# A change to a kernel

A Trainium2 kernel in Tile. Each change is traced through the code before it is run; then its result is given, and at the end why.

## The inputs

From the reference program:

~~~python
D_MODEL = 1024
BATCH = 1
SEQ = 256
DEPTH = 2
HEAD_DIM = 64
A_HEADS = 8
IDX_HEADS = 4
IDX_DIM = 64
TOPK_MAX = 256
B_HEADS = 4
B_VDIM = 2 * HEAD_DIM
D_A = A_HEADS * HEAD_DIM
D_B = B_HEADS * B_VDIM
FFN_HIDDEN = -(-8 * D_MODEL // (3 * 256)) * 256
ROPE_THETA = 10000.0
EPS = 1e-6
DENSE_Q_BLOCK = 128
SPARSE_Q_BLOCK = 32
POS_OFFSET_MAX = 4096
IN_WIDTHS = (D_A, D_A, D_A,
             IDX_HEADS * IDX_DIM, IDX_DIM, IDX_HEADS,
             B_HEADS * 2 * HEAD_DIM, B_HEADS * 2 * HEAD_DIM, D_B,
             2 * D_MODEL)
D_IN = sum(IN_WIDTHS)
kernel_name = "hybrid_dsa_diffattn_gated_swiglu"
_drawn_inputs = setup_inputs
def setup_inputs(seed: int = 0) -> dict:
    key = jax.random.key(seed)
    ks = jax.random.split(key, 20)
    f32 = jnp.float32
    def dense(k, shape, fan_in):
        return jax.random.normal(k, shape, f32) * (fan_in ** -0.5)
    def gain(k, shape):
        return 1.0 + 0.02 * jax.random.normal(k, shape, f32)
    x = jax.random.normal(ks[0], (BATCH, SEQ, D_MODEL), f32)
    offset = jax.random.randint(ks[1], (BATCH, 1), 0, POS_OFFSET_MAX, dtype=jnp.int32)
    positions = (offset + jnp.arange(SEQ, dtype=jnp.int32)[None, :]).astype(jnp.int32)
    return {
        "x": x,
        "positions": positions,
        "attn_norm": gain(ks[2], (DEPTH, D_MODEL)),
        "w_in": dense(ks[3], (DEPTH, D_MODEL, D_IN), D_MODEL),
        "gate_bias": 0.1 * jax.random.normal(ks[4], (DEPTH, 2 * D_MODEL), f32),
        "a_q_norm": gain(ks[5], (DEPTH, HEAD_DIM)),
        "a_k_norm": gain(ks[6], (DEPTH, HEAD_DIM)),
        "idx_k_norm": gain(ks[7], (DEPTH, IDX_DIM)),
        "b_q_norm": gain(ks[8], (DEPTH, HEAD_DIM)),
        "b_k_norm": gain(ks[9], (DEPTH, HEAD_DIM)),
        "diff_lambda": 0.1 * jax.random.normal(ks[10], (DEPTH, 4, HEAD_DIM), f32),
        "b_subln": gain(ks[11], (DEPTH, B_VDIM)),
        "w_up_a": dense(ks[12], (DEPTH, D_A, D_MODEL), D_A),
        "w_up_b": dense(ks[13], (DEPTH, D_B, D_MODEL), D_B),
        "w_out": dense(ks[14], (DEPTH, D_MODEL, D_MODEL), D_MODEL),
        "ffn_norm": gain(ks[15], (DEPTH, D_MODEL)),
        "w_ffn_in": dense(ks[16], (DEPTH, D_MODEL, 2 * FFN_HIDDEN), D_MODEL),
        "w_ffn_out": dense(ks[17], (DEPTH, FFN_HIDDEN, D_MODEL), FFN_HIDDEN),
    }
def setup_inputs(seed=0):
    import zlib
    import numpy as np
    out = dict(_drawn_inputs(seed))
    spreads = {}
    factors = {'a_q_norm': 8.0,
     'a_k_norm': 8.0,
     'idx_k_norm': 3.534,
     'b_q_norm': 3.821,
     'b_k_norm': 3.76,
     'b_subln': 3.839}
    for name, (base, spread) in spreads.items():
        noise = np.random.default_rng([zlib.crc32(name.encode()), seed]).standard_normal(out[name].shape)
        drawn = base * np.exp(spread * noise) if base else spread * noise
        out[name] = __import__('jax').numpy.asarray(drawn.astype(out[name].dtype))
    for name, factor in factors.items():
        out[name] = (out[name] * factor).astype(out[name].dtype)
    return out
~~~

## The kernel

This version passes the check below. Parts that the changes do not touch are left out, as marked.

~~~python
import math
from contextlib import ExitStack
import numpy as np
import concourse.bass as bass
import concourse.tile as tile
from concourse import mybir
from concourse._compat import with_exitstack
F32 = mybir.dt.float32
F32R = mybir.dt.float32r
I32 = mybir.dt.int32
AF = mybir.ActivationFunctionType
ALU = mybir.AluOpType
AX = mybir.AxisListType
PSUM = bass.MemoryType.PSUM
P = 128
S = 256
D = 1024
DEPTH = 2
NT = S // P
FF = 2816
NFO = FF // 256
TAIL = 2
EPS = 1e-6
TOPK = S // 4
NEG = -1.0e30
MARK = -3.0e38
CUT = -1.0e37
A_Q, A_K, A_V = 0, 512, 1024
IDX = 1536
IDXW = 256 + 64 + 4
B_Q, B_K, B_V = IDX + IDXW, IDX + IDXW + 512, IDX + IDXW + 1024
GATE = IDX + IDXW + 1536
CONST = P + 8 + NT + 32
LAM_INIT = [0.8 - 0.6 * math.exp(-0.3 * l) for l in range(DEPTH)]
KIND = {"aq": 0, "ak": 1, "ik": 2, "bq": 3, "bk": 4}
RING = 4
RAWS = 4
T2K = 17
STEPS_A = (4, 6, 7, 10, 12, 13)
STEPS_B = (2, 3, 4, 6, 7, 8)
A_AT, B_AT = (1, 8), (1, 3)
QK_T, IX_T, SC_AT = 4, 4, 1
TOP_AT = (1, 4)
MT_AT, FI_AT = 3, 3
QUAD_AT = (2, 2)
WO = ((0, 0, 0), (0, 1, 0), (0, 0, 1), (1, 0, 0), (1, 1, 0), (0, 1, 1), (1, 0, 1), (1, 1, 1))
FFN = (("D", 2), ("Q", 3), ("D", 5), ("Q", 6), ("D", 8), ("Q", 9))
LOOK = 4
ADDED = ("q3", "q5", "q7", "q9")
PRODUCTS = ("11", "21", "fo", "T2", "T3", "T1", "fo", "T4", "22")
LOADED = {"11": "11", "T1": "12", "21": "21", "22": "22"}
FRONT = ("gA0", "ix")
BLOCKS = ("ak", "aq", "av", "bk", "gA1", "bq", "bv", "gB0", "uA", "gB1", "uB")
def unit_order():
    o = []
    def blk(n):
        o.extend([(n, 0), (n, 1)])
# ... lines 58 to 63 left out
    for kind, s in FFN:
# ... lines 65 to 69 left out
ORDER = unit_order()
PACKED = [(u[0], LOADED[u[1]]) if u[0][0] == "q" else u for u in ORDER
          if u[0] != "ix" and (u[0][0] != "q" or u[1] in LOADED)]
@with_exitstack
def tile_trunk(ctx, tc, x, wpk, widx, gnorm, gbias, gqk, dlam, subln, const, out):
    nc = tc.nc
    cp = ctx.enter_context(tc.tile_pool(name="cp", bufs=1))
    wp = ctx.enter_context(tc.tile_pool(name="wp", bufs=1))
    pp = ctx.enter_context(tc.tile_pool(name="pp", bufs=1))
    tp = ctx.enter_context(tc.tile_pool(name="tp", bufs=2))
    sp = ctx.enter_context(tc.tile_pool(name="sp", bufs=6))
    ps = ctx.enter_context(tc.tile_pool(name="ps", bufs=4, space=PSUM))
    def small(w, name, tag=None, bufs=6):
        return sp.tile([P, w], F32, name=name, tag=tag or f"s{w}", bufs=bufs)
    def t2k(shape, name, dt=F32):
        return tp.tile(shape, dt, name=name, tag="t2k", bufs=T2K)
    def b8(shape, name, dt=F32):
        return pp.tile(shape, dt, name=name, tag="b8", bufs=5)
    def bank(name):
        return ps.tile([P, 512], F32, name=name, tag="ps", bufs=8)
    seq, uidx, where = [], {}, {}
# ... lines 91 to 98 left out
    held, ready, split = {}, [], [0]
    def raw_of(u):
        if u not in held:
            src, w = where[u]
            name = "raw" + "".join(str(a) for a in u)
            if u[2] == "22":
                raw = pp.tile([P, 2048], F32, name=name, tag="yT", bufs=1)
            else:
                raw = wp.tile([P, 2048], F32, name=name, tag="raw", bufs=RAWS)[:, :2 * w]
            for j in range(2):
                nc.sync.dma_start(raw[:, j * w:j * w + w], src[j])
            held[u] = raw
        return held[u]
    def new_ready(i):
        assert len(ready) == i
        ready.append([wp.tile([P, 2048], F32R, name=f"w{h}{i}", tag="w" + h, bufs=RING) for h in "hl"])
        return ready[i]
    def split_half(parts=1, between=None):
        n = split[0]
        split[0] += 1
        i, j = divmod(n, 2)
        hi, lo = ready[i] if j else new_ready(i)
        raw = raw_of(seq[i])
        w = raw.shape[-1] // 2
        m = w // parts
        for k in range(parts):
            c = slice(j * w + k * m, j * w + (k + 1) * m)
            nc.scalar.activation(hi[:, c], raw[:, c], AF.Copy)
            nc.vector.tensor_tensor(lo[:, c], raw[:, c], hi[:, c].bitcast(F32), ALU.subtract)
            if k == 0 and between:
                between()
    def ensure(k):
        while split[0] < 2 * min(k + 1, len(seq)):
            split_half()
    stage = {}
    diffs = {}
    def more(to, l, name, x):
        src, w = where[l, name, x]
        for j in range(2):
            nc.gpsimd.dma_start(to[:, j * w:j * w + w], src[j], accum_op=ALU.add)
    def sums(n):
        l, name, i = seq[n]
        D = diffs.setdefault((l, name), {})
        def B(x):
            return raw_of((l, name, x))
# ... lines 144 to 157 left out
    def high(n):
        u = seq[n]
        raw = diffs[u[:2]][u[2]] if str(u[2])[0] == "T" else raw_of(u)
        hi = new_ready(n)[0]
        m = 1 if u[1][0] == "q" and u[2][0] == "T" else 2
        w = 2048 // m
        for k in range(m):
            nc.scalar.activation(hi[:, k * w:k * w + w], raw[:, k * w:k * w + w], AF.Copy)
        stage["raw", n] = raw
    def low(n):
        nc.vector.tensor_tensor(ready[n][1], stage.pop(("raw", n)), ready[n][0].bitcast(F32), ALU.subtract)
        split[0] += 2
    def staged(k, end):
        for fn, m in ((high, k), (low, k - 1), (sums, k + 1)):
            n = max(stage.get(fn, 0), split[0] // 2)
            while n <= min(m, end):
                fn(n)
                n += 1
            stage[fn] = n
    def unit(l, name, i, kc, w):
        u = uidx[(l, name, i)]
        ensure(u)
        return [a[:, :kc * w].rearrange("p (a b) -> p a b", a=kc) for a in ready[u]]
    clock = {"q": 0, "n": 0}
    pend = []
    def later(d, fn):
        clock["n"] += 1
        pend.append((clock["q"] + d, clock["n"], fn))
    def tick():
        clock["q"] += 1
        while True:
            due = sorted([p for p in pend if p[0] <= clock["q"]], key=lambda p: p[:2])
            if not due:
                return
            pend.remove(due[0])
            due[0][2]()
    def thread(steps, start):
        for i, s in steps:
            later(start + i, s)
    def mm3(acc, stat, mov, first, last, more=False):
        (sh, sl), (mh, ml) = stat, mov
        nc.tensor.matmul(acc, lhsT=sh, rhs=mh, start=first, stop=False, skip_group_check=more)
        nc.tensor.matmul(acc, lhsT=sh, rhs=ml, start=False, stop=False, skip_group_check=more)
        nc.tensor.matmul(acc, lhsT=sl, rhs=mh, start=False, stop=last, skip_group_check=more)
    def tok(xT, kc, t):
        return [a[:, kc, t * P:(t + 1) * P] for a in xT]
    def transposes(b, src, chunks):
        for j, c in enumerate(chunks):
            nc.tensor.transpose(b[:, j * P:(j + 1) * P], src[:, c * P:(c + 1) * P], ident)
    xs = [cp.tile([P, D], F32, name=f"x{t}") for t in range(NT)]
    cst = cp.tile([P, CONST + 2 * P], F32, name="cst")
    ident, gcol, posi, ivf = [cst[:, a:b] for a, b in ((0, P), (P, P + 8), (P + 8, P + 8 + NT), (P + 8 + NT, CONST))]
    cb = cst[:, CONST:]
    mhalf = cp.tile([P, 8], F32, name="mhalf")
    nc.gpsimd.memset(mhalf, -0.5)
    def load_x(t, c):
        cs = slice(512 * c, 512 * c + 512)
        nc.sync.dma_start(xs[t][:, cs], x[0, t * P:(t + 1) * P, cs])
    def row(src, r, c, name):
        a = t2k([P, 512], name)
        nc.sync.dma_start(a, src[r:r + 1, 512 * c:512 * c + 512].to_broadcast([P, 512]))
        return a
    def gain_row(r, name):
        return [row(gnorm, r, c, f"{name}{c}") for c in range(2)]
    junk = cp.tile([P, D], F32, name="junk")
    def rsqrt(dst, mean, more=None):
        if more is None:
            nc.gpsimd.tensor_scalar(dst, mean, EPS, None, ALU.add)
        else:
            nc.gpsimd.tensor_scalar(dst, mean, more, EPS, ALU.add, ALU.add)
        nc.gpsimd.tensor_tensor(dst, dst, mhalf[:, :dst.shape[-1]], ALU.pow)
    def hilo(dh, dl_, src):
        nc.scalar.activation(dh, src, AF.Copy)
        nc.vector.tensor_tensor(dl_, src, dh.bitcast(F32), ALU.subtract)
    def heads(v, n):
        return v.rearrange("p (h d) -> p h d", h=n)
    def halves(v):
        return v.rearrange("p h (two d) -> p h two d", two=2)
    def new_norm(name, g):
        return {"h": {}, "g": g, "name": name, "ss": {},
                "T": (b8([P, 8, S], name + "Th", F32R), b8([P, 8, S], name + "Tl", F32R))}
    def norm_half(N, t, c):
        if t not in N["ss"]:
            N["ss"][t] = small(2, f"{N['name']}ss{t}")
        cs = slice(512 * c, 512 * c + 512)
        nc.scalar.activation(junk[:, :512], xs[t][:, cs], AF.Square, scale=1.0 / 32, accum_out=N["ss"][t][:, c:c + 1])
    rows = {}
    def row_factors(N, t):
        rows[t] = N["r", t], small(1, f"{N['name']}e{t}", "e", 4)
        nc.gpsimd.tensor_scalar(rows[t][1], N["r", t], 0.125, None, ALU.mult)
    def norm_sum(N, t):
        N["r", t] = r = small(1, f"{N['name']}r{t}")
        ss = N["ss"][t]
        rsqrt(r, ss[:, 0:1], ss[:, 1:2])
    def norm_scale(N, t):
        r = N["r", t]
        for c in range(2):
            cs = slice(512 * c, 512 * c + 512)
            N["h"][t, c] = t2k([P, 512], f"{N['name']}h{t}{c}")
            nc.vector.scalar_tensor_tensor(N["h"][t, c], xs[t][:, cs], r, N["g"][c], ALU.mult, ALU.mult)
    def gain_only(N, t, c):
        cs = slice(512 * c, 512 * c + 512)
        N["h"][t, c] = t2k([P, 512], f"{N['name']}h{t}{c}")
        nc.vector.tensor_tensor(N["h"][t, c], xs[t][:, cs], N["g"][c], ALU.mult)
    def norm_T(N, t, *gs):
        banks = []
        for g in gs or range(2):
            b = bank(f"{N['name']}T{t}{g}")
            transposes(b, N["h"][t, g], range(4))
            hilo(*[a[:, 4 * g:4 * g + 4, t * P:(t + 1) * P] for a in N["T"]], heads(b, 4))
            banks.append(b)
        return banks
    def keep_quarters(N, banks):
        N["f"] = [t2k([P, 512], f"{N['name']}f{g}") for g in range(2)]
        for f, b in zip(N["f"], banks):
            nc.scalar.activation(f, b, AF.Copy)
    def quarter_sums(N, banks):
        name = N["name"]
        f1, f2 = N["f"]
        tiles = [b8([P, 4, 4, P], f"{name}S{h}", F32R) for h in "hl"]
        N["S"] = [[a[:, i] for a in tiles] for i in range(4)]
        s1, s2, s3, s4 = [t2k([P, 512], f"{name}s{i}") for i in range(4)]
        nc.scalar.activation(s4, banks[1], AF.Copy)
        nc.vector.tensor_tensor(s1, s4, banks[0], ALU.subtract)
        nc.vector.tensor_tensor(s3, f1, banks[0], ALU.subtract)
        nc.vector.scalar_tensor_tensor(s2, s1, -1.0, f1, ALU.mult, ALU.subtract)
        nc.vector.scalar_tensor_tensor(s4, f2, -1.0, s2, ALU.mult, ALU.subtract)
        for i, v in ((0, s1), (3, s4), (1, s2), (2, s3)):
            hilo(*N["S"][i], heads(v, 4))
    def consts_in(l):
        gq = t2k([P, 512], f"gq{l}")[:, :320].rearrange("p (a b) -> p a b", a=5)
        nc.sync.dma_start(gq, gqk[l:l + 1, :].to_broadcast([P, 320]).rearrange("p (a b) -> p a b", a=5))
        sb = cp.tile([P, 1], F32, name=f"sb{l}")
        nc.sync.dma_start(sb, subln[l:l + 1, :].rearrange("o p -> p o"))
        dl = t2k([P, 512], f"dl{l}")
        nc.sync.dma_start(dl[:, :256], dlam[l:l + 1, :].to_broadcast([P, 256]))
        return gq, dl, sb
    early = ctx.enter_context(ExitStack())
    early.enter_context(tc.manual_schedule(engines={mybir.EngineType.DVE, mybir.EngineType.Activation}))
    nc.scalar.dma_start(cst[:, :CONST], const[:, :CONST])
    load_x(0, 0)
    raw_of(seq[0])
    load_x(1, 0)
    load_x(0, 1)
# ... lines 302 to 310 left out
    for _ in range(3):
        nc.tensor.matmul(warm[:, :256], lhsT=idle[:, :P], rhs=idle[:, :256], start=True, stop=True)
    NA = new_norm("a0", None)
# ... lines 314 to 317 left out
    MAGIC = 12582912.0
    posf = cp.tile([P, NT], F32, name="posf")
    pl = cp.tile([P, NT, 2, 64], F32, name="plain")
# ... lines 321 to 326 left out
        av, kv, rv = [a.rearrange("p (t two d) -> p two t d", t=NT, two=2) for a in (ang, k, r)]
# ... lines 328 to 330 left out
        for j, turn in ((0, 0.25), (1, 0.0)):
# ... lines 332 to 340 left out
    def sines(r):
        nc.scalar.activation(pl[:, :, :, 32:], r.rearrange("p (t two d) -> p t two d", t=NT, two=2), AF.Sin)
        nc.gpsimd.tensor_copy(pl[:, :, 0, :32], pl[:, :, 0, 32:])
        nc.gpsimd.tensor_scalar(pl[:, :, 1, :32], pl[:, :, 1, 32:], -1.0, None, ALU.mult)
    turns = angles()
    def layer_consts(l, gq, dl, sb):
        nc.gpsimd.tensor_scalar(sb, sb, 1.0 - LAM_INIT[l], None, ALU.mult)
        tabs = []
        for t in range(NT):
            cg = pp.tile([P, 5, 64], F32, name=f"cg{l}{t}", tag=f"cg{t}")
            sg = pp.tile([P, 5, 64], F32, name=f"sg{l}{t}", tag=f"sg{t}")
            nc.gpsimd.tensor_tensor(cg, gq, plain[t][:, 0:1, :].to_broadcast([P, 5, 64]), ALU.mult)
            gv = gq.rearrange("p a (two d) -> p a two d", two=2)
            for half in range(2):
                nc.gpsimd.tensor_tensor(
                    sg[:, :, 32 * half:32 * half + 32], gv[:, :, 1 - half, :],
                    plain[t][:, 1:2, 32 * half:32 * half + 32].to_broadcast([P, 5, 32]), ALU.mult)
            tabs.append((cg, sg))
        dv = dl[:, :256].rearrange("p (a two d) -> p a two d", a=2, two=2)
        pr = heads(dl[:, 256:384], 2)
        nc.vector.tensor_tensor(pr, dv[:, :, 0, :], dv[:, :, 1, :], ALU.mult)
        e2 = cp.tile([P, 2], F32, name=f"e2{l}")
        nc.vector.tensor_reduce(e2, pr, AX.X, ALU.add)
        nlam = cp.tile([P, 1], F32, name=f"nlam{l}")
        def lam():
            tc.keep_in_program_order(nc.scalar.activation(e2, e2, AF.Exp))
            nc.vector.tensor_tensor(nlam, e2[:, 1:2], e2[:, 0:1], ALU.subtract)
            nc.vector.tensor_scalar(nlam, nlam, -LAM_INIT[l], None, ALU.add)
        return tabs, sb, nlam, lam
    lays = [None, None]
    def rope(dst, src, cg, sg, n, name):
        b = t2k([P, 512], name + "b")[:, :n * 64]
        nc.vector.tensor_tensor(dst, src, cg[:, None, :].to_broadcast([P, n, 64]), ALU.mult)
        nc.vector.tensor_tensor(halves(heads(b, n)), halves(src)[:, :, ::-1, :],
                                halves(sg[:, None, :].to_broadcast([P, n, 64])), ALU.mult)
        nc.vector.tensor_tensor(dst, dst, heads(b, n), ALU.add)
    def qk_finish(acc, l, t, kind, dst, rq=None):
        name = f"{kind}{l}{t}"
        cg, sg = lays[l][0][t]
        i = KIND[kind]
        r = small(8, name + "r") if rq is None else rq
        rt, r8 = rows[t]
        for h in range(8):
            nc.scalar.activation(junk[:, 64 * h:64 * h + 64], acc[:, 64 * h:64 * h + 64], AF.Square, scale=r8,
                                 accum_out=r[:, h:h + 1])
        rsqrt(r, r)
        if rq is None:
            nc.vector.tensor_scalar(r, r, rt, None, ALU.mult)
            src = t2k([P, 512], name + "xn")
            nc.vector.tensor_tensor(heads(src, 8), heads(acc, 8), r[:, :, None].to_broadcast([P, 8, 64]), ALU.mult)
        else:
            src = acc
            nc.vector.tensor_scalar(r, r, rt, 0.125, ALU.mult, ALU.mult)
        q = t2k([P, 512], name + "q")
        rope(heads(q, 8), heads(src, 8), cg[:, i, :], sg[:, i, :], 8, name)
        def fin():
            b = bank(name + "T")
            transposes(b, q, range(4))
            nc.scalar.activation(dst(), heads(b, 4), AF.Copy)
        later(QK_T, fin)
    def idx_finish(acc, l, t, I):
        name = f"ix{l}{t}"
        cg, sg = lays[l][0][t]
        iw = I["iw"][t]
        rt, r8 = rows[t]
        nc.vector.tensor_scalar(iw, acc[:, 320:324], rt, rt, ALU.mult, ALU.mult)
        r = small(1, name + "r")
        nc.scalar.activation(junk[:, :64], acc[:, 256:320], AF.Square, scale=r8, accum_out=r)
        rsqrt(r, r)
        q = t2k([P, 512], name + "q")
        rope(heads(q[:, :256], 4), heads(acc[:, :256], 4), plain[t][:, 0, :], plain[t][:, 1, :], 4, name)
        kn = q[:, 384:448]
        nc.vector.tensor_scalar(kn, acc[:, 256:320], r, rt, ALU.mult, ALU.mult)
        rope(heads(q[:, 256:320], 1), heads(kn, 1), cg[:, 2, :], sg[:, 2, :], 1, name + "k")
        nc.vector.tensor_copy(q[:, 320:384], q[:, 256:320])
        def fin():
            b = bank(name + "T")
            transposes(b, q, range(3))
            nc.scalar.activation(I["iqT"][t], heads(b[:, :256], 2), AF.Copy)
            nc.scalar.activation(I["ikT"][:, t * P:(t + 1) * P], b[:, 256:384], AF.Copy)
            later(SC_AT, lambda: indexer(l, t, I))
        later(IX_T, fin)
    def indexer(l, t, I):
        K = (t + 1) * P
        o = S - K
        name = f"sc{l}{t}"
        iqT, ikT, iw, nb = I["iqT"][t], I["ikT"], I["iw"][t], I["nb"][t]
        w = nb[:, :K]
        d = [bank(f"{name}d{j}") for j in range(2)]
        for pr in range(2):
            for j in range(2):
                nc.tensor.matmul(d[j][:, pr * S:pr * S + K], lhsT=iqT[64 * j:64 * j + 64, pr, :],
                                 rhs=ikT[64 * j:64 * j + 64, :K], start=True, stop=True)
        for j in range(2):
            rd = t2k([P, 512], f"{name}r{j}")
            dv = heads(d[j], 2)[:, :, :K]
            rv = heads(rd, 2)[:, :, :K]
            nc.scalar.activation(rv, dv, AF.Relu, scale=0.0625)
            for pr in range(2):
                prev = cb[:, o:o + K] if pr == 0 and j == 0 else w
                nc.vector.scalar_tensor_tensor(w, rv[:, pr, :], iw[:, 2 * pr + j:2 * pr + j + 1], prev,
                                               ALU.mult, ALU.add)
        def topk():
            for _ in range(TOPK // 8):
                m8 = small(8, name + "m8", "m8", 2)
                nc.vector.max(m8, w)
                nc.vector.match_replace(w, m8, w, MARK)
            nc.vector.tensor_scalar(w, w, CUT, NEG, ALU.is_gt, ALU.mult)
            if t == 0:
                nc.vector.tensor_tensor(w, w, cb[:, o:o + K], ALU.min)
        later(TOP_AT[t], topk)
    def qk(st, name, qT, kT, c, K):
        st["d"] = [bank(f"{name}l{j}") for j in range(2)]
        for i in range(2):
            for j in range(2):
                nc.tensor.matmul(st["d"][j][:, i * S:i * S + K], lhsT=qT[64 * j:64 * j + 64, c + i, :],
                                 rhs=kT[64 * j:64 * j + 64, c + i, :K], start=True, stop=True)
    def exps(st, name, c, K, bias, s, rq):
        i = c % 2
        m = t2k([P, 512], name + "m")
        mx = small(2, name + "x", "mx")
        for j in range(2):
            nc.vector.tensor_tensor_reduce(m[:, j * S:j * S + K], st["d"][j][:, i * S:i * S + K], bias, 1.0, MARK,
                                           ALU.add, ALU.max, accum_out=mx[:, j:j + 1])
        r = rq[:, 2 * c:2 * c + 2]
        nc.vector.scalar_tensor_tensor(mx, mx, -1.0, r, ALU.mult, ALU.mult)
        for j in range(2):
            nc.scalar.activation(m[:, j * S:j * S + K], m[:, j * S:j * S + K], AF.Exp, bias=mx[:, j:j + 1],
                                 scale=r[:, j:j + 1], accum_out=s[:, j:j + 1])
        return m
    def pair_steps(STEPS, st, first, exp_fn, T_fn, pv_fn, fin):
        return [
            (0, lambda: (first(), st["qk"](0), exp_fn(0), exp_fn(1))),
            (STEPS[0], lambda: T_fn(0)),
            (STEPS[1], lambda: (T_fn(1), pv_fn(0))),
            (STEPS[2], lambda: (st["qk"](2), exp_fn(2), exp_fn(3), pv_fn(1))),
            (STEPS[3], lambda: T_fn(2)),
            (STEPS[4], lambda: (T_fn(3), pv_fn(2))),
            (STEPS[5], lambda: (pv_fn(3), fin())),
        ]
    def attn_a(l, t, q, kT, v, nb, yT, rq):
        K = (t + 1) * P
        n = t + 1
        st = {"e": {}, "eT": {}}
        def first():
            st["pv"] = bank(f"Apv{l}{t}")
            st["s"] = small(8, f"As{l}{t}", "As", 2)
        st["qk"] = lambda c: qk(st, f"A{l}{t}{c}", q[t], kT, c, K)
        def exp_fn(c):
            st["e"][c] = exps(st, f"A{l}{t}{c}", c, K, nb[:, :K], st["s"][:, 2 * c:2 * c + 2], rq)
        def T_fn(c):
            b = bank(f"A{l}{t}{c}T")
            e = st["e"].pop(c)
            for j in range(2):
                for k in range(n):
                    nc.tensor.transpose(b[:, (n * j + k) * P:(n * j + k + 1) * P],
                                        e[:, j * S + k * P:j * S + k * P + P], ident)
            eT = t2k([P, 512], f"A{l}{t}{c}eT")
            nc.scalar.activation(eT[:, :2 * K], b[:, :2 * K], AF.Copy)
            st["eT"][c] = eT
        def pv_fn(c):
            eT = st["eT"].pop(c)
            for j in range(2):
                h = 2 * c + j
                for k in range(n):
                    nc.tensor.matmul(st["pv"][:, 64 * h:64 * h + 64],
                                     lhsT=eT[:, (n * j + k) * P:(n * j + k + 1) * P],
                                     rhs=v[:, k, 64 * h:64 * h + 64], start=(k == 0), stop=(k == n - 1))
        def fin():
            r = small(8, f"Ar{l}{t}")
            nc.vector.reciprocal(r, st["s"])
            y = t2k([P, 512], f"Ay{l}{t}")
            nc.vector.tensor_tensor(heads(y, 8), heads(st["pv"], 8), r[:, :, None].to_broadcast([P, 8, 64]), ALU.mult)
            def yt():
                b = bank(f"AyT{l}{t}")
                transposes(b, y, range(4))
                hilo(*[a[:, :, t * P:(t + 1) * P] for a in yT], heads(b, 4))
            later(2, yt)
        return pair_steps(STEPS_A, st, first, exp_fn, T_fn, pv_fn, fin)
    def attn_b(l, t, q, kT, v, yT, rq):
        K = (t + 1) * P
        n = t + 1
        o = S - K
        st = {"e": {}, "eT": {}}
        _, sb, nlam, _ = lays[l]
        def first():
            st["pv"] = bank(f"Bpv{l}{t}")
            st["s"] = small(8, f"Bs{l}{t}", "As", 2)
            st["r"] = small(8, f"Br{l}{t}", "Br", 2)
        st["qk"] = lambda c: qk(st, f"B{l}{t}{c}", q[t], kT, c, K)
        def exp_fn(h):
            name = f"B{l}{t}{h}"
            s = st["s"][:, 2 * h:2 * h + 2]
            r = st["r"][:, 2 * h:2 * h + 2]
            e = exps(st, name, h, K, cb[:, o:o + K], s, rq)
            nc.vector.reciprocal(r, s)
            cf = small(1, name + "c", "cf")
            nc.vector.scalar_tensor_tensor(cf, r[:, 1:2], nlam, s[:, 0:1], ALU.mult, ALU.mult)
            nc.vector.scalar_tensor_tensor(e[:, :K], e[:, S:S + K], cf, e[:, :K], ALU.mult, ALU.add)
            st["e"][h] = e
        def T_fn(h):
            b = bank(f"B{l}{t}{h}T")
            transposes(b, st["e"].pop(h), range(n))
            eT = t2k([P, 512], f"B{l}{t}{h}eT")
            nc.scalar.activation(eT[:, :K], b[:, :K], AF.Copy)
            st["eT"][h] = eT
        def pv_fn(h):
            eT = st["eT"].pop(h)
            for k in range(n):
                nc.tensor.matmul(st["pv"][:, P * h:P * h + P], lhsT=eT[:, k * P:(k + 1) * P],
                                 rhs=v[:, k, P * h:P * h + P], start=(k == 0), stop=(k == n - 1))
        def fin():
            name = f"Bf{l}{t}"
            ss = small(4, name + "ss")
            for h in range(4):
                nc.scalar.activation(junk[:, P * h:P * h + P], st["pv"][:, P * h:P * h + P], AF.Square,
                                     accum_out=ss[:, h:h + 1])
            r1 = st["r"].rearrange("p (h c) -> p h c", c=2)[:, :, 0]
            w = small(4, name + "w")
            nc.vector.scalar_tensor_tensor(w, ss, 1.0 / P, r1, ALU.mult, ALU.mult)
            nc.vector.tensor_tensor(w, w, r1, ALU.mult)
            rsqrt(w, w)
            nc.vector.tensor_tensor(w, w, r1, ALU.mult)
            y = t2k([P, 512], name + "y")
            nc.vector.tensor_tensor(heads(y, 4), heads(st["pv"], 4), w[:, :, None].to_broadcast([P, 4, P]), ALU.mult)
            def yt():
                b = bank(name + "T")
                transposes(b, y, range(4))
                yh, yl = [a[:, :, t * P:(t + 1) * P] for a in yT]
                nc.scalar.activation(yh, heads(b, 4), AF.Copy, scale=sb)
                nc.vector.scalar_tensor_tensor(yl, heads(b, 4), sb, yh.bitcast(F32), ALU.mult, ALU.subtract)
            later(3, yt)
        return pair_steps(STEPS_B, st, first, exp_fn, T_fn, pv_fn, fin)
    def by_tok(acc, xT, t, W, k0, nk, first, last):
        for kc in range(nk):
            mm3(acc, tok(xT, k0 + kc, t), [a[:, kc, :] for a in W], first and kc == 0, last and kc == nk - 1)
    def tok_block(l, name, xT, t, evac, ncol=512, mid=None):
        acc = bank(f"{name}{l}{t}")
        for half in range(2):
            by_tok(acc[:, :ncol], xT, t, unit(l, name, half, 4, ncol), 4 * half, 4, half == 0, half == 1)
            if half == 1:
                evac(acc)
            if ncol == 512 or half == 1:
                tick()
            if half == 0 and mid:
                mid()
    def first_block(name, xT, evacs):
        acc = [bank(f"{name}0{t}") for t in range(NT)]
        def part(half, t, k0=0, nk=4):
            W = [heads(a, 4)[:, k0:k0 + nk] for a in ready[half]]
            first, last = half == 0 and k0 == 0, half == 1 and k0 + nk == 4
            by_tok(acc[t], xT, t, W, 4 * half + k0, nk, first, last)
            if last:
                evacs[t](acc[t])
            if k0 + nk == 4:
                tick()
        def trans(t, g):
            b = [bank(f"a0T{t}{g}{i}") for i in range(2)]
            for c in range(4):
                transposes(b[c % 2][:, c // 2 * P:], xs[t], [4 * g + c])
            return t, g, b
        def chunk(d, c):
            t, g, b = d
            hi, lo = [a[:, 4 * g + c, t * P:(t + 1) * P] for a in NA["T"]]
            b, gain = b[c % 2][:, c // 2 * P:c // 2 * P + P], gcol[:, 4 * g + c:4 * g + c + 1]
            nc.scalar.activation(hi, b, AF.Copy, scale=gain)
            nc.vector.scalar_tensor_tensor(lo, b, gain, hi.bitcast(F32), ALU.mult, ALU.subtract)
        def halves_with(d):
            chunk(d, 0)
            split_half(parts=2, between=lambda: chunk(d, 1))
            chunk(d, 2)
            split_half(parts=2, between=lambda: chunk(d, 3))
        def squares(t):
            NA["ss"][t] = small(2, f"a0ss{t}")
            nc.scalar.activation(junk, xs[t], AF.Square, scale=1.0 / 32, accum_out=NA["ss"][t][:, :1])
            NA["r", t] = small(1, f"a0r{t}")
            rsqrt(NA["r", t], NA["ss"][t][:, :1])
            row_factors(NA, t)
        def chunks(d):
            for c in range(4):
                chunk(d, c)
# ... lines 622 to 632 left out
        for _ in range(2):
# ... lines 634 to 636 left out
        for _ in range(2):
            split_half()
        lays[0] = layer_consts(0, *C0)
        early.close()
        part(1, 0, 2, 2)
        part(1, 1)
    def ups(l, g, yT, evac):
        for t in range(NT):
            for c in range(2):
                acc = bank(f"{g}{l}{c}{t}")
                by_tok(acc, yT, t, unit(l, g, c, 4, 512), 0, 4, True, True)
                evac(c, t, acc)
                tick()
    for l in range(DEPTH):
        xT = NA["T"]
        I = {"iqT": [pp.tile([P, 2, P], F32, name=f"iqT{l}{t}", tag=f"iqT{t}") for t in range(NT)],
             "ikT": pp.tile([P, S], F32, name=f"ikT{l}", tag="ikT"),
             "iw": [cp.tile([P, 4], F32, name=f"iw{l}{t}") for t in range(NT)],
             "nb": [pp.tile([P, S], F32, name=f"nb{l}{t}", tag=f"nb{t}") for t in range(NT)]}
        KV = [b8([P, 2, 1024], f"KV{i}{l}") for i in range(2)]
        K8 = [a[:, 0].rearrange("p (c k) -> p c k", c=4) for a in KV]
        V8 = [a[:, 1].rearrange("p (t d) -> p t d", t=NT) for a in KV]
        Q = {"aq": {}, "bq": {}}
        def q_dst(kind, t):
            def f():
                Q[kind][t] = t2k([P, 4, P], f"{kind}T{l}{t}")
                return Q[kind][t]
            return f
        def k_dst(i, t):
            return lambda: K8[i][:, :, t * P:(t + 1) * P]
        def k_fin(kind, i, t):
            return lambda acc: qk_finish(acc, l, t, kind, k_dst(i, t))
        RQ = {(kind, t): cp.tile([P, 8], F32, name=f"rq{kind}{l}{t}") for kind in ("aq", "bq") for t in range(NT)}
        def q_fin(kind, t):
            return lambda acc: qk_finish(acc, l, t, kind, q_dst(kind, t), RQ[kind, t])
        def v_fin(i, t):
            return lambda acc: nc.scalar.activation(V8[i][:, t, :], acc, AF.Copy, scale=rows[t][0])
        gA, gB, yA, yB, mT = [], [], [], [], []
        cols = [slice(512 * c, 512 * c + 512) for c in range(2)]
        def y_tiles(n):
            both = pp.tile([P, 2, 4, S], F32R, name=f"{n}{l}", tag="yT", bufs=1)
            return [both[:, i] for i in range(2)]
        def up_a(c, t, acc):
            nc.vector.tensor_tensor(gA[0][:, t, cols[c]], acc, gA[0][:, t, cols[c]], ALU.mult)
        def up_b(c, t, acc):
            m = t2k([P, 512], f"m{l}{c}{t}")
            nc.vector.tensor_tensor(m, acc, gB[0][:, t, cols[c]], ALU.mult)
            nc.vector.tensor_tensor(m, m, gA[0][:, t, cols[c]], ALU.add)
            def fin():
                b = bank(f"mT{l}{c}{t}")
                transposes(b, m, range(4))
                hilo(*[a[:, 4 * c:4 * c + 4, t * P:(t + 1) * P] for a in mT], heads(b, 4))
            later(MT_AT, fin)
        gb = {}
        def g_fin(g, c, t):
            G = gA if g == "gA" else gB
            if not G:
                G.append(b8([P, NT, D], f"{g}{l}"))
            if t == 0:
                gb[g, c] = row(gbias, l, 2 * (g == "gB") + c, f"{g}{l}{c}b")
            def f(acc):
                nc.vector.scalar_tensor_tensor(G[0][:, t, cols[c]], acc, rows[t][0], gb[g, c], ALU.mult, ALU.add)
                if c == 1 and t == 1:
                    nc.scalar.activation(G[0], G[0], AF.Sigmoid)
            return f
        fins = {"ix": lambda t: lambda acc: idx_finish(acc, l, t, I),
                "ak": lambda t: k_fin("ak", 0, t), "bk": lambda t: k_fin("bk", 1, t),
                "aq": lambda t: q_fin("aq", t), "bq": lambda t: q_fin("bq", t),
                "av": lambda t: v_fin(0, t), "bv": lambda t: v_fin(1, t)}
        def block(name, t, mid=None):
            fin = g_fin(name[:2], int(name[2]), t) if name[0] == "g" else fins[name](t)
            tok_block(l, name, xT, t, fin, IDXW if name == "ix" else 512, mid)
            if name == "av" and t == 0:
                yA.extend(y_tiles("yA"))
                for i in range(NT):
                    thread(attn_a(l, i, Q["aq"], K8[0], V8[0], I["nb"][i], yA, RQ["aq", i]), A_AT[i])
            if name == "bv" and t == 0:
                lays[l][3]()
                for i in range(NT):
                    thread(attn_b(l, i, Q["bq"], K8[1], V8[1], yB, RQ["bq", i]), B_AT[i])
# ... lines 717 to 735 left out
        NF = new_norm(f"f{l}", gain_row(DEPTH + l, f"gf{l}"))
        wacc = {}
        for n, (c, k, t) in enumerate(WO):
            if n == 7:
                keep_quarters(NF, norm_T(NF, 0))
            if k == 0:
                wacc[c, t] = bank(f"wo{l}{c}{t}")
            by_tok(wacc[c, t], mT, t, unit(l, "wo", 2 * c + k, 4, 512), 4 * k, 4, k == 0, k == 1)
            if k == 1:
                cs = slice(512 * c, 512 * c + 512)
                nc.vector.tensor_tensor(xs[t][:, cs], xs[t][:, cs], wacc[c, t], ALU.add)
                norm_half(NF, t, c)
                if c == 1:
                    norm_sum(NF, t)
                    norm_scale(NF, t)
            tick()
        fT = NF["T"]
        aT = {}
        if l + 1 < DEPTH:
# ... lines 755 to 770 left out
        def fi_fin(s, t, acc):
            g = t2k([P, 512], f"sg{l}{s}{t}")
            nc.scalar.activation(g[:, :S], acc[:, :S], AF.Silu)
            nc.vector.tensor_tensor(g[:, S:], g[:, :S], acc[:, S:], ALU.mult)
            later(FI_AT, lambda: hidden_T(s, t, g, range(2, 4)))
        last = l + 1 == DEPTH
        def fo_part(s, t, c, a=0, b=512):
            W = unit(l, "fo", s, 2, D)
# ... lines 779 to 786 left out
            if end:
                cs = slice(512 * c + a, 512 * c + b)
                nc.vector.tensor_tensor(xs[t][:, cs], xs[t][:, cs], facc[t, c][:, a:b], ALU.add)
        def slab(s, t, mid=None):
            tok_block(l, f"fi{s}", fT, t, lambda acc: fi_fin(s, t, acc), mid=mid)
        fo_next = [0]
        def ahead(name, i):
            staged(uidx[l, name, i] + LOOK, uidx[l, "fo", NFO - 1])
        def fo_all():
            s = fo_next[0]
            fo_next[0] += 1
            for t in range(NT):
                for c in range(2):
                    fo_part(s, t, c)
                tick()
                if t == 0:
                    ahead("fo", s)
        def dense(s):
            acc = [bank(f"fi{s}{l}{t}") for t in range(NT)]
            for half in range(2):
                for t in range(NT):
                    by_tok(acc[t], fT, t, unit(l, f"fi{s}", half, 4, 512), 4 * half, 4, half == 0, half == 1)
                    if half == 1:
                        fi_fin(s, t, acc[t])
                    tick()
                ahead(f"fi{s}", half)
        def quad(s):
            name = f"{l}{s}"
            def A(t, g):
                return [a[:, 4 * g:4 * g + 4, t * P:(t + 1) * P] for a in fT]
            S1, S2, S3, S4 = NF["S"]
            def product(acc, stat, n, first, fins=()):
                W = unit(l, f"q{s}", n, 4, 512)
                for kc in range(4):
                    mm3(acc, [a[:, kc, :] for a in stat], [w[:, kc, :] for w in W],
                        first and kc == 0, kc == 3, not first)
                for fin in fins:
                    fin()
                tick()
                ahead(f"q{s}", n)
            G, U = [[t2k([P, 512], f"{n}{t}{name}") for t in range(NT)] for n in "gu"]
            def copied(to, p):
                return lambda: nc.scalar.activation(to, p, AF.Copy)
            def plus(to, p):
                return lambda: nc.vector.tensor_tensor(to, to, p, ALU.add)
            def silu(t):
                return lambda: nc.scalar.activation(G[t], G[t], AF.Silu)
            def gated(t, up):
                def f():
                    nc.vector.scalar_tensor_tensor(U[t], up, -1.0, G[t], ALU.mult, ALU.mult)
                    later(QUAD_AT[t], lambda: hidden_T(s, t, U[t], range(4)))
                return f
            X = bank(f"qX{name}")
            product(X, A(0, 0), "11", True, [copied(G[0], X)])
            Y = bank(f"qY{name}")
            product(Y, A(0, 1), "21", True, [plus(G[0], Y), silu(0)])
            fo_all()
            product(X, S2, "T2", False, [copied(G[1], X)])
            Z = bank(f"qZ{name}")
            product(Z, S3, "T3", True)
            product(X, S1, "T1", False, [copied(U[1], X), plus(U[1], Z)])
            fo_all()
            product(Z, A(1, 1), "T4", False, [plus(G[1], Z), silu(1), gated(1, U[1])])
            product(X, S4, "22", False, [gated(0, X)])
        slab(0, 0)
        slab(1, 0, mid=lambda: quarter_sums(NF, norm_T(NF, 1)))
        with tc.manual_schedule(engines={mybir.EngineType.DVE, mybir.EngineType.Activation}):
            for i in range(2):
                slab(i, 1, mid=lambda: ahead(f"fi{i}", 0))
                ahead(f"fi{i}", 1)
            for kind, s in FFN:
                if kind == "Q":
                    quad(s)
                else:
                    dense(s)
                    if fo_next[0]:
                        fo_all()
            fo_all()
        if l + 1 < DEPTH:
            NA = new_norm(f"a{l + 1}", gain_row(l + 1, f"ga{l + 1}"))
        for t in range(NT):
# ... lines 868 to 888 left out
    def lay(w):
        return w.reshape(2, w.shape[0] // (2 * P), P, w.shape[1]).transpose(0, 2, 1, 3).reshape(2, P, -1)
# ... lines 891 to 912 left out
def kernel(x, positions, attn_norm, w_in, gate_bias, a_q_norm, a_k_norm, idx_k_norm, b_q_norm, b_k_norm,
# ... lines 914 to 937 left out
    aps = {k: nc.dram_tensor(k, v.shape, mybir.dt.from_np(v.dtype), kind="ExternalInput").ap()
           for k, v in arrays.items()}
    out = nc.dram_tensor("out", (1, S, D), F32, kind="ExternalOutput").ap()
    with tile.TileContext(nc) as tc:
        with tc.manual_schedule(engines={mybir.EngineType.PE, mybir.EngineType.Pool}):
            tile_trunk(tc, out=out, **aps)
    r = run_bass_kernel_spmd(nc, [arrays], core_ids=[0])
    return r.results[0]["out"]
~~~

## The check

Each version is built for the chip and then run in the instruction-level simulator with its race detector on. The run must end, and the outputs must be finite and agree with the reference within bounds. A version can fail by a data race, a semaphore race, a deadlock, NaN or inf, wrong values, a read of memory that it has not written, or a refusal by the build. The simulator fills memory that was never written with NaN and refuses most reads of bytes that still belong to an earlier tile. Tile gives a tile its slot at its first write; tiles of one tag take their slots in the order in which the code first writes them, while other ready work may be reordered; a deadlock over slots is found when the kernel is built.

## Change 1, to the kernel above

~~~diff
--- before.py
+++ after.py
@@ -1,5 +1,4 @@
 import math
-from contextlib import ExitStack
 import numpy as np
 import concourse.bass as bass
 import concourse.tile as tile
@@ -39,8 +38,8 @@
 STEPS_A = (4, 6, 7, 10, 12, 13)
 STEPS_B = (2, 3, 4, 6, 7, 8)
 A_AT, B_AT = (1, 8), (1, 3)
-QK_T, IX_T, SC_AT = 4, 4, 1
-TOP_AT = (1, 4)
+TURN, QK_T, IX_T, SC_AT = 2, 2, 4, 1
+TOP_AT = (0, 4)
 MT_AT, FI_AT = 3, 3
 QUAD_AT = (2, 2)
 WO = ((0, 0, 0), (0, 1, 0), (0, 0, 1), (1, 0, 0), (1, 1, 0), (0, 1, 1), (1, 0, 1), (1, 1, 1))
@@ -127,9 +126,33 @@
             nc.vector.tensor_tensor(lo[:, c], raw[:, c], hi[:, c].bitcast(F32), ALU.subtract)
             if k == 0 and between:
                 between()
+    owed = []
+    def split_high():
+        n = split[0]
+        split[0] += 1
+        i, j = divmod(n, 2)
+        hi, lo = ready[i] if j else new_ready(i)
+        raw = raw_of(seq[i])
+        w = raw.shape[-1] // 2
+        c = slice(j * w, (j + 1) * w)
+        nc.scalar.activation(hi[:, c], raw[:, c], AF.Copy)
+        owed.append((i, lo[:, c], raw[:, c], hi[:, c].bitcast(F32)))
+    def pay(keep=0):
+        while len(owed) > keep:
+            nc.vector.tensor_tensor(*owed.pop(0)[1:], ALU.subtract)
     def ensure(k):
         while split[0] < 2 * min(k + 1, len(seq)):
-            split_half()
+            split_high()
+        if owed and owed[0][0] <= k:
+            pay()
+    base = [0]
+    steady = [False]
+    def advance():
+        if steady[0]:
+            room = 2 * min(base[0] + RING, len(seq)) - split[0]
+            for _ in range(2 if room > 3 else min(room, 1)):
+                split_high()
+            pay(1)
     stage = {}
     diffs = {}
     def more(to, l, name, x):
@@ -188,7 +211,7 @@
         while True:
             due = sorted([p for p in pend if p[0] <= clock["q"]], key=lambda p: p[:2])
             if not due:
-                return
+                return advance()
             pend.remove(due[0])
             due[0][2]()
     def thread(steps, start):
@@ -292,8 +315,6 @@
         dl = t2k([P, 512], f"dl{l}")
         nc.sync.dma_start(dl[:, :256], dlam[l:l + 1, :].to_broadcast([P, 256]))
         return gq, dl, sb
-    early = ctx.enter_context(ExitStack())
-    early.enter_context(tc.manual_schedule(engines={mybir.EngineType.DVE, mybir.EngineType.Activation}))
     nc.scalar.dma_start(cst[:, :CONST], const[:, :CONST])
     load_x(0, 0)
     raw_of(seq[0])
@@ -363,7 +384,7 @@
         nc.vector.tensor_reduce(e2, pr, AX.X, ALU.add)
         nlam = cp.tile([P, 1], F32, name=f"nlam{l}")
         def lam():
-            tc.keep_in_program_order(nc.scalar.activation(e2, e2, AF.Exp))
+            nc.scalar.activation(e2, e2, AF.Exp)
             nc.vector.tensor_tensor(nlam, e2[:, 1:2], e2[:, 0:1], ALU.subtract)
             nc.vector.tensor_scalar(nlam, nlam, -LAM_INIT[l], None, ALU.add)
         return tabs, sb, nlam, lam
@@ -384,20 +405,22 @@
             nc.scalar.activation(junk[:, 64 * h:64 * h + 64], acc[:, 64 * h:64 * h + 64], AF.Square, scale=r8,
                                  accum_out=r[:, h:h + 1])
         rsqrt(r, r)
-        if rq is None:
-            nc.vector.tensor_scalar(r, r, rt, None, ALU.mult)
-            src = t2k([P, 512], name + "xn")
-            nc.vector.tensor_tensor(heads(src, 8), heads(acc, 8), r[:, :, None].to_broadcast([P, 8, 64]), ALU.mult)
-        else:
-            src = acc
-            nc.vector.tensor_scalar(r, r, rt, 0.125, ALU.mult, ALU.mult)
-        q = t2k([P, 512], name + "q")
-        rope(heads(q, 8), heads(src, 8), cg[:, i, :], sg[:, i, :], 8, name)
-        def fin():
-            b = bank(name + "T")
-            transposes(b, q, range(4))
-            nc.scalar.activation(dst(), heads(b, 4), AF.Copy)
-        later(QK_T, fin)
+        def turn():
+            if rq is None:
+                nc.vector.tensor_scalar(r, r, rt, None, ALU.mult)
+                src = t2k([P, 512], name + "xn")
+                nc.vector.tensor_tensor(heads(src, 8), heads(acc, 8), r[:, :, None].to_broadcast([P, 8, 64]), ALU.mult)
+            else:
+                src = acc
+                nc.vector.tensor_scalar(r, r, rt, 0.125, ALU.mult, ALU.mult)
+            q = t2k([P, 512], name + "q")
+            rope(heads(q, 8), heads(src, 8), cg[:, i, :], sg[:, i, :], 8, name)
+            def fin():
+                b = bank(name + "T")
+                transposes(b, q, range(4))
+                nc.scalar.activation(dst(), heads(b, 4), AF.Copy)
+            later(QK_T, fin)
+        later(TURN, turn)
     def idx_finish(acc, l, t, I):
         name = f"ix{l}{t}"
         cg, sg = lays[l][0][t]
@@ -431,24 +454,25 @@
             for j in range(2):
                 nc.tensor.matmul(d[j][:, pr * S:pr * S + K], lhsT=iqT[64 * j:64 * j + 64, pr, :],
                                  rhs=ikT[64 * j:64 * j + 64, :K], start=True, stop=True)
+        rds = [t2k([P, 512], f"{name}r{j}") for j in range(2)]
         for j in range(2):
-            rd = t2k([P, 512], f"{name}r{j}")
-            dv = heads(d[j], 2)[:, :, :K]
-            rv = heads(rd, 2)[:, :, :K]
-            nc.scalar.activation(rv, dv, AF.Relu, scale=0.0625)
-            for pr in range(2):
-                prev = cb[:, o:o + K] if pr == 0 and j == 0 else w
-                nc.vector.scalar_tensor_tensor(w, rv[:, pr, :], iw[:, 2 * pr + j:2 * pr + j + 1], prev,
-                                               ALU.mult, ALU.add)
-        def topk():
-            for _ in range(TOPK // 8):
+            nc.scalar.activation(heads(rds[j], 2)[:, :, :K], heads(d[j], 2)[:, :, :K], AF.Relu, scale=0.0625)
+        def weigh():
+            for j in range(2):
+                for pr in range(2):
+                    prev = cb[:, o:o + K] if pr == 0 and j == 0 else w
+                    nc.vector.scalar_tensor_tensor(w, heads(rds[j], 2)[:, pr, :K], iw[:, 2 * pr + j:2 * pr + j + 1],
+                                                   prev, ALU.mult, ALU.add)
+        def select():
+            for _ in range(2):
                 m8 = small(8, name + "m8", "m8", 2)
                 nc.vector.max(m8, w)
                 nc.vector.match_replace(w, m8, w, MARK)
+        def mask():
             nc.vector.tensor_scalar(w, w, CUT, NEG, ALU.is_gt, ALU.mult)
             if t == 0:
                 nc.vector.tensor_tensor(w, w, cb[:, o:o + K], ALU.min)
-        later(TOP_AT[t], topk)
+        thread(((0, weigh), *((i + TOP_AT[t], select) for i in range(TOPK // 16)), (TOPK // 16 + TOP_AT[t], mask)), 1)
     def qk(st, name, qT, kT, c, K):
         st["d"] = [bank(f"{name}l{j}") for j in range(2)]
         for i in range(2):
@@ -533,11 +557,13 @@
             s = st["s"][:, 2 * h:2 * h + 2]
             r = st["r"][:, 2 * h:2 * h + 2]
             e = exps(st, name, h, K, cb[:, o:o + K], s, rq)
-            nc.vector.reciprocal(r, s)
-            cf = small(1, name + "c", "cf")
-            nc.vector.scalar_tensor_tensor(cf, r[:, 1:2], nlam, s[:, 0:1], ALU.mult, ALU.mult)
-            nc.vector.scalar_tensor_tensor(e[:, :K], e[:, S:S + K], cf, e[:, :K], ALU.mult, ALU.add)
             st["e"][h] = e
+            def rest():
+                nc.vector.reciprocal(r, s)
+                cf = small(1, name + "c", "cf")
+                nc.vector.scalar_tensor_tensor(cf, r[:, 1:2], nlam, s[:, 0:1], ALU.mult, ALU.mult)
+                nc.vector.scalar_tensor_tensor(e[:, :K], e[:, S:S + K], cf, e[:, :K], ALU.mult, ALU.add)
+            later(1, rest)
         def T_fn(h):
             b = bank(f"B{l}{t}{h}T")
             transposes(b, st["e"].pop(h), range(n))
@@ -557,12 +583,17 @@
                                      accum_out=ss[:, h:h + 1])
             r1 = st["r"].rearrange("p (h c) -> p h c", c=2)[:, :, 0]
             w = small(4, name + "w")
-            nc.vector.scalar_tensor_tensor(w, ss, 1.0 / P, r1, ALU.mult, ALU.mult)
-            nc.vector.tensor_tensor(w, w, r1, ALU.mult)
-            rsqrt(w, w)
-            nc.vector.tensor_tensor(w, w, r1, ALU.mult)
             y = t2k([P, 512], name + "y")
-            nc.vector.tensor_tensor(heads(y, 4), heads(st["pv"], 4), w[:, :, None].to_broadcast([P, 4, P]), ALU.mult)
+            def mean():
+                nc.vector.scalar_tensor_tensor(w, ss, 1.0 / P, r1, ALU.mult, ALU.mult)
+                nc.vector.tensor_tensor(w, w, r1, ALU.mult)
+                rsqrt(w, w)
+            def scaled():
+                nc.vector.tensor_tensor(w, w, r1, ALU.mult)
+                nc.vector.tensor_tensor(heads(y, 4), heads(st["pv"], 4), w[:, :, None].to_broadcast([P, 4, P]),
+                                        ALU.mult)
+            later(1, mean)
+            later(2, scaled)
             def yt():
                 b = bank(name + "T")
                 transposes(b, y, range(4))
@@ -637,10 +668,11 @@
         for _ in range(2):
             split_half()
         lays[0] = layer_consts(0, *C0)
-        early.close()
+        steady[0] = True
         part(1, 0, 2, 2)
         part(1, 1)
     def ups(l, g, yT, evac):
+        base[0] = uidx[l, g, 0]
         for t in range(NT):
             for c in range(2):
                 acc = bank(f"{g}{l}{c}{t}")
@@ -704,6 +736,7 @@
                 "aq": lambda t: q_fin("aq", t), "bq": lambda t: q_fin("bq", t),
                 "av": lambda t: v_fin(0, t), "bv": lambda t: v_fin(1, t)}
         def block(name, t, mid=None):
+            base[0] = uidx[l, name, 0]
             fin = g_fin(name[:2], int(name[2]), t) if name[0] == "g" else fins[name](t)
             tok_block(l, name, xT, t, fin, IDXW if name == "ix" else 512, mid)
             if name == "av" and t == 0:
@@ -736,6 +769,7 @@
         NF = new_norm(f"f{l}", gain_row(DEPTH + l, f"gf{l}"))
         wacc = {}
         for n, (c, k, t) in enumerate(WO):
+            base[0] = uidx[l, "wo", 0 if n < 3 else 1 if n < 6 else 2]
             if n == 7:
                 keep_quarters(NF, norm_T(NF, 0))
             if k == 0:
@@ -747,7 +781,7 @@
                 norm_half(NF, t, c)
                 if c == 1:
                     norm_sum(NF, t)
-                    norm_scale(NF, t)
+                    later(2, lambda t=t: norm_scale(NF, t))
             tick()
         fT = NF["T"]
         aT = {}
@@ -848,20 +882,24 @@
             fo_all()
             product(Z, A(1, 1), "T4", False, [plus(G[1], Z), silu(1), gated(1, U[1])])
             product(X, S4, "22", False, [gated(0, X)])
+        base[0] = uidx[l, "fi0", 0]
         slab(0, 0)
         slab(1, 0, mid=lambda: quarter_sums(NF, norm_T(NF, 1)))
-        with tc.manual_schedule(engines={mybir.EngineType.DVE, mybir.EngineType.Activation}):
-            for i in range(2):
-                slab(i, 1, mid=lambda: ahead(f"fi{i}", 0))
-                ahead(f"fi{i}", 1)
-            for kind, s in FFN:
-                if kind == "Q":
-                    quad(s)
-                else:
-                    dense(s)
-                    if fo_next[0]:
-                        fo_all()
-            fo_all()
+        ensure(uidx[l, "fi1", 1])
+        steady[0] = False
+        for i in range(2):
+            slab(i, 1, mid=lambda: ahead(f"fi{i}", 0))
+            ahead(f"fi{i}", 1)
+        for kind, s in FFN:
+            if kind == "Q":
+                quad(s)
+            else:
+                dense(s)
+                if fo_next[0]:
+                    fo_all()
+        fo_all()
+        base[0] = uidx[l, "fo", NFO - TAIL]
+        steady[0] = True
         if l + 1 < DEPTH:
             NA = new_norm(f"a{l + 1}", gain_row(l + 1, f"ga{l + 1}"))
         for t in range(NT):
@@ -939,7 +977,8 @@
            for k, v in arrays.items()}
     out = nc.dram_tensor("out", (1, S, D), F32, kind="ExternalOutput").ap()
     with tile.TileContext(nc) as tc:
-        with tc.manual_schedule(engines={mybir.EngineType.PE, mybir.EngineType.Pool}):
+        with tc.manual_schedule(engines={mybir.EngineType.PE, mybir.EngineType.Pool, mybir.EngineType.DVE,
+                                         mybir.EngineType.Activation}):
             tile_trunk(tc, out=out, **aps)
     r = run_bass_kernel_spmd(nc, [arrays], core_ids=[0])
     return r.results[0]["out"]
~~~

### Trace

1. The diff, hunk by hunk.
 - Import: `ExitStack` goes.
 - Constants: `TURN, QK_T = 2, 2`; `TOP_AT = (0, 4)`.
 - Weights: `split_high`, `owed`, `pay`, `advance`, `base`, `steady` write the rings `wh`/`wl` (4 slots each) and read `raw`. `tick` ends in `advance()`.
 - `early` and the inner `manual_schedule` go; the outer one now names PE, Pool, DVE and Activation. `keep_in_program_order` in `lam` goes.
 - `qk_finish`: `turn` is deferred 2 ticks, so a bank `acc` and `r` live longer.
 - `indexer`: `weigh`, `select`, `mask` become steps on `nb`.
 - `attn_b`: `rest` is deferred 1 tick, reading the tag `As` tile `s`; `mean` and `scaled` are deferred in `fin`.
 - `norm_scale` is deferred 2 ticks; `base` is set per block, `wo`, `ups`, FFN; `steady` is switched.

2. Weight splitting: can `lo` be read before it is written? `ensure(k)` runs `split_high` up to unit k, then `if owed and owed[0][0] <= k: pay()`. `owed` is in unit order, so every subtraction for units up to k is issued before `unit` returns. Closed.

3. Can `split_high` overwrite a weight unit still to be read? `room` caps `split[0]` at `2 * (base + 4)`, so the furthest unit is base + 3, whose slot was that of base - 1. In `block`, base is the block's own first unit, so for the blocks of `BLOCKS` base - 1 has had its last matmul traced. For `WO`, units `2 * c + k` run 0,1,0,2,3,1,2,3. Base 0 covers n = 0..2, base 1 covers n = 3..5 (unit 1 is last used at n = 5), base 2 covers n = 6, 7. Closed for `WO` by that list.

4. The FFN switch: `ensure(uidx[l, "fi1", 1])` finishes the splits and pays them, then `steady[0] = False`. `staged` starts from `split[0] // 2`; the ensure ends on an even count unless an earlier advance went further. Base at `fi0` half 0 allows units through `fi1` half 1 only, exactly that unit. Closed.

5. `qk_finish`: evacuation is at clock q, `turn` at q+2, `fin` at q+4, the old transpose time. `rt`, `cg`, `sg` are captured at the call. `acc` is held one more half block, and no other write goes to that bank.

6. `indexer` against `attn_a`. With `ix` t0 evacuated at q0, `indexer` is at q0+5, `weigh` at q0+6, selects at q0+6..9, mask at q0+10. `weigh` and the first select are both due at q0+6, and the call number puts `weigh` first. 4 selects of 2 rounds give the former `TOPK // 8` = 8 rounds. For t1 the offset is 4, so in layer 0 the mask is at q0+15. In the order of `BLOCKS`, `ak`, `aq` and half of `av` (10 ticks) come before the A threads, so the first is near q0+13 and the second near q0+20. The masks come first. Closed.

7. `attn_b` steps: `exp_fn(0)`, `exp_fn(1)` at 0, `rest` at 1, `T_fn(0)` at 2; `exp_fn(2)`, `exp_fn(3)` at 4, `rest` at 5, `T_fn(2)` at 6. `mean` is at fin+1, `scaled` at fin+2, `yt` at fin+3. Each value precedes its reader. `norm_scale` for t1 comes due at the first tick of `slab(0, 0)`, before `norm_T(NF, 1)` in `slab(1, 0)`. Closed as to values.

8. All four compute engines are now held in program order, so a tag must never need more live tiles, in traced order, than its bufs. Does tag `As` hold? Writers: `st["s"] = small(8, f"As{l}{t}", "As", 2)` in `attn_a` and `small(8, f"Bs{l}{t}", "As", 2)` in `attn_b`: two slots for four tiles per layer.

9. Clock for it. A 512-column `tok_block` ticks twice per token tile, so four times per block. Let q be the clock when the A threads are made, after `av` t0. A0 (start 1): steps at 1,5,7,8,11,13,14. A1 (start 8): steps at 8,12,14,15,18,20,21. Then `av` t1 takes ticks 1-2, `bk` 3-6, `gA1` 7-10, `bq` 11-14, `bv` t0 15-16, and the B threads are made at 16. B0: steps at 17,19,20,21,23,24,25. B1: steps at 19,21,22,23,25,26,27.

10. The block loop (lines 717 to 735) and part of `unit_order` are left out. Is the count upheld by printed code? `gB0` would take 19-22 and `uA` 23 on; A1's `yt` is at 21+2 = 23, just before `uA` reads t1 at ticks 25-26. `gB1` takes 27-30 and `uB` starts at 31; B1's `yt` is at 27+3 = 30. The order in `BLOCKS` agrees with both consumers.

11. Slots of `As`. As0 is first written at q+1 and last read by `nc.vector.reciprocal(r, st["s"])` in A0's fin at q+14. As1 is first written at q+8 and last read by the same line at q+21. Bs0 is first written at q+17 and takes the slot of As0; its last `rest` is at q+22. Bs1 is first written at q+19 by the `AF.Exp` with `accum_out=s[:, j:j + 1]`. At that point As1 and Bs0 are both live, so Bs1 needs a third slot.

12. Can that write merely wait? It needs As1 released, so the DVE reciprocal at q+21 must complete. That reciprocal reads only values written by q+15, so ACT stalling does not itself stop it. DVE order decides: at q+20 comes B1's `rest`, `nc.vector.reciprocal(r, s)`, with `s` in Bs1. It waits for the blocked `AF.Exp`. The A1 reciprocal stands behind it on DVE. Cycle: ACT Exp of B1 waits for As1's release; the release waits for DVE's A1 reciprocal; that is queued behind B1's `rest`, which waits for the Exp. Deferring `rest` by one tick is one tick too few, since 20 is below 21.

13. Why does the earlier version not close the same cycle? There `early.close()` freed DVE and ACT, so A1's reciprocal could go ahead of B1's. PE stayed ordered: B1's `T_fn(0)` and A1's last step are both due at q+21, and `sorted` by number puts A1, registered earlier, first. So PE did not block A1. The full `manual_schedule` removes precisely that freedom.

14. Another tag: `Br` holds only Br0 and Br1 per layer and fits its 2; `cf` is written and read inside one `rest`. The `mx` tile is finished within `exps`. These add no fault.

15. Forecast: the values and the weight ring hold, but the third live `As` tile at q+19 in layer 0 should make a slot cycle between ACT and DVE, found when the kernel is built. The reservation is the left-out block loop, whose tick count step 10 supports. No other fault was found to come earlier.

Verdict before the run: it deadlocks (chance of passing: 12 in 100).

### Result

The version deadlocked.

~~~text
DeadlockException: Deadlock detected!
Tile Bs01_1396 (needed by I-1409, InstActivation from kernel.py::492) is waiting for a slot of tag 'As' of pool 'sp' (bufs=2); all of that tag's slots are held by As01_1020, Bs00_1323.
Tile raw0uB0_1721 (needed by I-1722, InstDMACopy from kernel.py::108) is waiting for a slot of tag 'raw' of pool 'wp' (bufs=4); all of that tag's slots are held by raw0gB10_1597, raw0gB11_1633, raw0uA0_1420, raw0uA1_1466.
If the tiles on a line above must be live at the same time, raise bufs= for their tag or give some of them another tag.
  line 979, in kernel: with tile.TileContext(nc) as tc:
~~~

## Trying a fix

Steps 11 and 12 found it: tile Bs01, first written by the `AF.Exp` of `exps`, waits for tag `As` (bufs=2), held by As01 and Bs00. A third slot is needed; the `raw` line reports raw0uB0 waiting behind splits queued after that Exp.

~~~diff
--- before.py
+++ after.py
@@ -509,5 +509,5 @@
         def first():
             st["pv"] = bank(f"Apv{l}{t}")
-            st["s"] = small(8, f"As{l}{t}", "As", 2)
+            st["s"] = small(8, f"As{l}{t}", "As", 3)
         st["qk"] = lambda c: qk(st, f"A{l}{t}{c}", q[t], kT, c, K)
         def exp_fn(c):
@@ -550,5 +550,5 @@
         def first():
             st["pv"] = bank(f"Bpv{l}{t}")
-            st["s"] = small(8, f"Bs{l}{t}", "As", 2)
+            st["s"] = small(8, f"Bs{l}{t}", "As", 3)
             st["r"] = small(8, f"Br{l}{t}", "Br", 2)
         st["qk"] = lambda c: qk(st, f"B{l}{t}{c}", q[t], kT, c, K)
~~~

As0 ends at q+14, so with three slots Bs1 takes its place at q+19 while As1 and Bs0 stay live; one more small tile costs little space. The main risk is tag `b8`: `gB` is its sixth tile, first written on DVE after q+19, and it waits for `KV0`, read until q+21. PE and ACT appear to reach that read without later DVE work. The left-out layer boundary remains a risk, but passing is more likely. Chance of passing: 76 in 100.

The patched version passed the check.

The run confirms that three slots suffice and that `gB` waiting for `KV0` closes no cycle; that argument rested partly on the left-out block loop. It does not show which order the build chose there, and the patched version was not run on a chip. The patch cures the fault, adds no order, keeps the whole change and costs one eight-column tile; no other printed line takes a tile of tag `As`.

## Why change 1 failed

The rule is that, on engines held in program order, a tag needs a slot for each tile live at once where the releasing read stands behind an instruction that depends on the waiting write, through its data or through work queued behind it. It comes from the code and the message. Before the change the slots and the clock were the same, but `early.close()` left DVE and Activation free to reorder, so the releasing reciprocal could go first.

On a chip. The build stops while the instructions are being ordered, so no program exists and nothing reaches a chip.

The trace in hindsight. Steps 11 and 12 decided it: they name the waiting tile, the holders and the Exp, as the message does.

Two remarks go too far: the "must never" of step 8, since a write may wait where no cycle forms, as step 12 itself asks, and the last sentence of step 12.

The recounted ticks agree: A1 at 8, 12, 14, 15, 18, 20, 21; B1 at 19, 21, 22, 23, 25, 26, 27.

Steps 3, 4, 6, 9 and 10 rest partly on the left-out block loop and `unit_order`. The result supports the clock of step 9. The patched version, which differs only in the slot count, settles steps 3 to 7 and 14 as far as this check goes.

The remark in step 12 that one tick is "one tick too few" was not run. With the units in the order of `BLOCKS` a second tick would not have helped: in the tick at q+19 `advance()` queues two splits of uA0 on Activation behind the Exp, and `pay(1)` puts the subtraction of the first on DVE, ahead of the reciprocal of A1.

To carry over. When a change puts more engines under `manual_schedule`, lay each tag's first writes and last reads on the traced clock and compare the greatest number live with `bufs`. Where it is exceeded, check whether the releasing read, or anything it needs, stands in its engine's order behind the waiting write itself, a consumer of it, or an instruction that waits for work queued behind it.
